# A change to a kernel

A Trainium2 kernel in raw Bass. Each change is traced through the code before it is run; then its result is given, and at the end why.

## The inputs

From the reference program:

~~~python
D_MODEL = 1024
BATCH = 1
SEQ = 512
DEPTH = 1
CHUNK = 128
SGU_HEADS = 8
SGU_HEAD_DIM = D_MODEL // SGU_HEADS
SGU_WIDTH = SGU_HEADS * SGU_HEAD_DIM
POOL_WINDOWS = (2, 4, 8, 16)
POOL_GROUPS = len(POOL_WINDOWS)
POOL_WIDTH = D_MODEL
POOL_GROUP_DIM = POOL_WIDTH // POOL_GROUPS
N_BRANCHES = 2
SPLIT_SGU = 2 * SGU_WIDTH
SPLIT_POOL = SPLIT_SGU + POOL_WIDTH
IN_WIDTH = SPLIT_POOL + N_BRANCHES * D_MODEL
N_EXPERTS = 16
N_EXPERT_GROUPS = 4
EXPERTS_PER_GROUP = N_EXPERTS // N_EXPERT_GROUPS
TOP_K = 2
D_EXPERT = D_MODEL // 2
N_MOD = 6
EPS = 1e-6
kernel_name = 'hybrid_sgu_pool_grouped_moe_adaln'
_drawn_inputs = setup_inputs
def setup_inputs(seed: int = 0) -> dict:
    key = jax.random.key(seed)
    ks = jax.random.split(key, 24)
    f32 = jnp.float32
    nrm = lambda k, shape, s: jax.random.normal(k, shape, f32) * s
    L, D = DEPTH, D_MODEL
    return {
        'x': nrm(ks[0], (BATCH, SEQ, D), 1.0),
        'c': nrm(ks[1], (BATCH, D), 1.0),
        'w_ada': nrm(ks[2], (L, D, N_MOD * D), 0.5 * D ** -0.5),
        'b_ada': nrm(ks[3], (L, N_MOD * D), 0.02),
        'norm_mix_g': 1.0 + nrm(ks[4], (L, D), 0.02),
        'w_in': nrm(ks[5], (L, D, IN_WIDTH), D ** -0.5),
        'v_norm_g': 1.0 + nrm(ks[6], (L, SGU_WIDTH), 0.02),
        'sgu_w': nrm(ks[7], (L, SGU_HEADS, CHUNK, CHUNK), CHUNK ** -0.5),
        'sgu_b': 1.0 + nrm(ks[8], (L, SGU_HEADS, CHUNK), 0.1),
        'pool_w': nrm(ks[9], (L, POOL_GROUPS, POOL_GROUP_DIM, POOL_GROUP_DIM), POOL_GROUP_DIM ** -0.5),
        'pool_scale': 1.0 + nrm(ks[10], (L, POOL_WIDTH), 0.1),
        'w_branch_a': nrm(ks[11], (L, SGU_WIDTH, D), SGU_WIDTH ** -0.5),
        'w_branch_b': nrm(ks[12], (L, POOL_WIDTH, D), POOL_WIDTH ** -0.5),
        'w_out': nrm(ks[13], (L, D, D), D ** -0.5),
        'norm_ffn_g': 1.0 + nrm(ks[14], (L, D), 0.02),
        'router_w': nrm(ks[15], (D, N_EXPERTS), D ** -0.5),
        'router_bias': nrm(ks[16], (N_EXPERTS,), 0.01),
        'w_exp_gate': nrm(ks[17], (L, N_EXPERTS, D, D_EXPERT), D ** -0.5),
        'w_exp_up': nrm(ks[18], (L, N_EXPERTS, D, D_EXPERT), D ** -0.5),
        'w_exp_down': nrm(ks[19], (L, N_EXPERTS, D_EXPERT, D), D_EXPERT ** -0.5),
        'final_norm_g': 1.0 + nrm(ks[20], (D,), 0.02),
    }
def setup_inputs(seed=0):
    import zlib
    import numpy as np
    out = dict(_drawn_inputs(seed))
    spreads = {}
    factors = {'norm_mix_g': 6.159,
     'v_norm_g': 17.753,
     'final_norm_g': 8.116,
     'norm_ffn_g': 8.0,
     'router_bias': 4.248}
    for name, (base, spread) in spreads.items():
        noise = np.random.default_rng([zlib.crc32(name.encode()), seed]).standard_normal(out[name].shape)
        drawn = base * np.exp(spread * noise) if base else spread * noise
        out[name] = jnp.asarray(drawn.astype(out[name].dtype))
    for name, factor in factors.items():
        out[name] = (out[name] * factor).astype(out[name].dtype)
    return out
~~~

## The kernel

This version passes the check below. Parts that the changes do not touch are left out, as marked.

~~~python
from contextlib import ExitStack
import concourse.bass as bass
from concourse import mybir
F32 = mybir.dt.float32
F32R = mybir.dt.float32r
I32 = mybir.dt.int32
ALU = mybir.AluOpType
ACT = mybir.ActivationFunctionType
AX_X = mybir.AxisListType.X
ds = bass.ds
P = 128
SEQ = 512
NT = SEQ // P
D = 1024
ND = D // P
NH = 8
E = 16
EG = 4
FE = D // 2
NF = FE // P
WINDOWS = (2, 4, 8, 16)
EPS = 1e-6
CH = 2048
CC = CH // ND
RING_A = 4
RING = 6
V0, U0, P0, G0, O0 = 0, 4, 8, 12, 28
M0 = 32
RAW_ADA = 8
RAW_V = RAW_ADA
RAW_G = RAW_V + G0
RAW_O = RAW_G + 32
TILES_MAX = E + 8
SKIP = 5000
def tokens_moe_kernel(nc, A, out):
# ... lines 36 to 43 left out
    x_rows = A["x"][0].rearrange("(t p) d -> p t d", p=P)
    out_rows = out[0].rearrange("(t p) d -> p t d", p=P)
    hf_dram = nc.dram_tensor("hf_rows", (SEQ, D), F32, kind="Internal").ap()
    y_dram = nc.dram_tensor("expert_rows", (2 * SEQ + 1, D), F32, kind="Internal").ap()
# ... lines 48 to 50 left out
    with ctx:
        def sb(name, shape, dt=F32):
            return ctx.enter_context(nc.sbuf_tensor(name, shape, dt))
        def sem(name):
            return ctx.enter_context(nc.semaphore(name))
        ps = ctx.enter_context(nc.psum_tensor("ps", [P, 8, 512], F32))
        raw = sb("raw", [P, RING, CH])
        wsplit = sb("wsplit", [P, RING, 2, CH], F32R)
        mx = sb("mx", [P, NT * D])
        tmp = sb("tmp", [P, 2 * D])
        ident = sb("ident", [P, P])
        ones = sb("ones", [P, P])
        before = sb("before", [P, P])
        iota1 = sb("iota1", [P, P])
        router = sb("router", [P, ND, E])
        cols = sb("cols", [P, 32])
        c_silu = sb("c_silu", [P, ND])
        mod_cols = sb("mod_cols", [P, 16])
        gain = sb("gain", [P, ND])
        stats = sb("stats", [P, 32])
        nrm = sb("nrm", [P, 2 * NT])
        inv_count = sb("inv_count", [P, 16])
# ... lines 73 to 85 left out
        with nc.sbuf_tensor("hT", [P, 2, ND, SEQ], F32R) as hT:
            pass
        hgT = sb("hgT", [P, 2, ND, P], F32R)
        aT = sb("aT", [P, 2, NF, P], F32R)
        work = sb("work", [P, 5 * D])
        v = raw[:, 4:6, :].rearrange("p s c -> p (s c)")
        macc_a = raw[:, 4, :]
        macc_b = raw[:, 4:6, :].rearrange("p s c -> p (s c)")
        hf = raw[:, 4:6, :].rearrange("p s (t d) -> p (s t) d", d=D)
        shf, gff = raw[:, 0, 0:D], raw[:, 0, D:2 * D]
        ya = wsplit[:, 2:4, :, :].rearrange("p s a (b n) -> p s (a b) n", n=SEQ)
        yb = wsplit[:, 4:6, :, :].rearrange("p s a (b n) -> p s (a b) n", n=SEQ)
        wnat = tmp[:, D:2 * D]
        wsT = tmp[:, 0:D]
        bsb = tmp[:, D:2 * D]
        rows32 = raw[0:32, 5, D:D + P]
        gm = tmp[:, 0:D]
        hg = work[:, 0:D]
        y = work[:, D:2 * D]
        act_g = work[:, 2 * D:2 * D + FE]
        a_t = work[:, 2 * D + FE:3 * D]
        gf = tmp[:, D:2 * D]
        hfT = work[:, 0:2 * D].rearrange("p (b k m) -> p b k m", b=2, m=P)
        sel = work[:, 3 * D:3 * D + NT * P].rearrange("p (t m) -> p t m", t=NT)
        rt = work[:, 3 * D + NT * P:5 * D]
        gfin = work[:, 4 * D:5 * D]
        rows_in = sem("rows_in")
        x_in = [sem(f"x_in{t}") for t in range(NT)]
        wnat_in, bsb_in, router_in, ba_in, bb_in = map(sem, ("wnat_in", "bsb_in", "router_in", "ba_in", "bb_in"))
        bias_in, wpool_in, gff_in, x_again = map(sem, ("bias_in", "wpool_in", "gff_in", "x_again"))
        landed = [sem(f"landed{s}") for s in range(RING)]
        hi_ready, lo_ready, chunk_used, ada_used, ada_step = map(
            sem, ("hi_ready", "lo_ready", "chunk_used", "ada_used", "ada_step"))
        consts, pool_step, causal, cols_t, cols_ready, c_ready = map(
            sem, ("consts", "pool_step", "causal", "cols_t", "cols_ready", "c_ready"))
        macc_zero, maccb_zero = map(sem, ("macc_zero", "maccb_zero"))
        ws_t, ws_ready, squares, xhat_ready, xT_t, mod_mm, mod_ready, gain_ready = map(
            sem, ("ws_t", "ws_ready", "squares", "xhat_ready", "xT_t", "mod_mm", "mod_ready", "gain_ready"))
        h_aff, h_hi, h_lo = map(sem, ("h_aff", "h_hi", "h_lo"))
        chain = sem("chain")
        v_gelu, v_centred, v_square, v_ready, u_ready = map(
            sem, ("v_gelu", "v_centred", "v_square", "v_ready", "u_ready"))
# ... lines 128 to 143 left out
        x_tiles = mx[:, :].rearrange("p (t d) -> p t d", t=NT)
# ... lines 145 to 151 left out
        def small(n):
            at[0] += n
            return rt[:, at[0] - n:at[0]]
# ... lines 155 to 164 left out
        def mix_hi(act, activation, i):
            for j in range(2):
                m = 2 * (3 - i) + j
                act.wait_ge(mix_mm, 2 * i + j + 1)
                activation(yb[:, 0, m, :], ps[:, 2 * i + j, :], ACT.Copy,
                           scale=cols[:, 24 + m:25 + m]).then_inc(yb_hi, 1)
        def mix_lo(dve, V, i):
            for j in range(2):
                m = 2 * (3 - i) + j
                dve.wait_ge(yb_hi, 2 * i + j + 1)
                V.scalar_tensor_tensor(out=yb[:, 1, m, :], in0=ps[:, 2 * i + j, :], scalar=cols[:, 24 + m:25 + m],
                                       in1=yb[:, 0, m, :].bitcast(F32), op0=ALU.mult,
                                       op1=ALU.subtract).then_inc(yb_lo, 1)
        def turned(act, activation, t):
            act.wait_ge(hf_t, t + 1)
            if t >= 2:
                act.wait_ge(logits_mm, t - 1)
            activation(hfT[:, t % 2, :, :].rearrange("p k m -> p (k m)"), ps[:, 0:2, :].rearrange("p b n -> p (b n)"),
                       ACT.Copy).then_inc(hfT_ready, 1)
        def final(dve, V, step, inv_rms, t):
            dve.wait_ge(fin_sq, t + 1)
            inv_rms(28 + t, 1)
            dve.wait_ge(gfin_in, 16)
            V.scalar_tensor_tensor(out=x_tiles[:, t, :], in0=x_tiles[:, t, :], scalar=stats[:, 28 + t:29 + t],
                                   in1=gfin, op0=ALU.mult, op1=ALU.mult).then_inc(fin_ready, 1)
        block = ctx.enter_context(nc.Block())
        def split_slot(n):
            return n % 2 if n < M0 else (n - M0 + 2) % RING
        def raw_place(n):
            r = RAW_V + n if n < G0 else (RAW_O + n - O0 if n >= O0 else None)
            return r % RING_A, 16 * (r // RING_A + 1)
        def wait_reg(engine, semaphore, value, least=1):
            if not isinstance(value, int):
                value = engine.to_reg(value)
            engine.wait_ge(semaphore, least)
            engine.wait_ge(semaphore, value)
        @block.sync
        def _(sp):
            def load(slot, src, k):
                sp.dma_start(raw[:, slot, :].rearrange("p (k n) -> p k n", k=k), src).then_inc(landed[slot], 16)
            for r in range(RAW_ADA):
                if r >= RING_A:
                    sp.wait_ge(ada_used, r - RING_A + 1)
                load(r % RING_A, w_ada[:, :, r * CC:(r + 1) * CC], ND)
            for n in range(V0, G0):
                if n < RING_A:
                    sp.wait_ge(ada_used, RING_A + n + 1)
                else:
                    sp.wait_ge(lo_ready, n - RING_A + 1)
                if n < U0:
                    half, kh = n // 2, n % 2
                    load(n % RING_A, w_in[:, 4 * kh:4 * kh + 4, D + half * 512:D + half * 512 + 512], 4)
                elif n < P0:
# ... lines 218 to 221 left out
            sp.wait_ge(s_mm, NH)
            sp.dma_start(raw[:, 4, :].rearrange("p (a n) -> p a n", n=256),
                         A["pool_w"][0].rearrange("g (k p) n -> p (g k) n", p=P)).then_inc(wpool_in, 16)
            with sp.Fori(0, 4) as q:
                for j, (w, c0) in enumerate(((w_in, 3 * D), (w_a, 0), (w_in, 4 * D), (w_b, 0))):
                    wait_reg(sp, lo_ready, q * 4 + (P0 + 1 + j))
                    wait_reg(sp, ada_used, q * 4 + (5 + j))
                    load(j, w[:, :, ds(q * CC + c0, CC)], ND)
                for j in range(4):
                    wait_reg(sp, lo_ready, q * 4 + (G0 + 1 + j))
                    load(j, w_ada[:, :, ds(q * (4 * CC) + (2 * D + j * CC), CC)], ND)
            for j in range(4):
                sp.wait_ge(ada_used, RAW_ADA + 12 + j + 1)
                half, kh = j // 2, j % 2
                load(j, w_out[:, 4 * kh:4 * kh + 4, half * 512:half * 512 + 512], 4)
            sp.wait_ge(m_lo, ND)
            sp.dma_start(mx[:, :].rearrange("p (t d) -> p t d", t=NT), x_rows).then_inc(x_again, 16)
            sp.wait_ge(lo_ready, O0 + 1)
            sp.dma_start(gff, A["norm_ffn_g"][0].partition_broadcast(P)).then_inc(gff_in, 16)
# ... lines 241 to 250 left out
            def weights(i, e, e_prev):
                for c in range(RING):
                    wait_reg(sp, lo_ready, i * 6 + (30 + c - 5))
                    if c < 4:
                        w, k0, k = (w_gate if c < 2 else w_up), 4 * (c % 2), 4
                        src = w[ds(e, 1), :, k0:k0 + k, :]
                    else:
                        k0, k = 2 * (c - 4), 2
                        src = w_down[ds(e_prev, 1), :, k0:k0 + k, :]
                    load(c, src.rearrange("a p k f -> (a p) k f"), k)
# ... lines 261 to 274 left out
            for t in range(NT):
                sp.dma_start(raw[:, t, :], y_pairs[t]).then_inc(y_in[t], 16)
            for t in range(NT):
                sp.wait_ge(fin_ready, t + 1)
                sp.dma_start(out_rows[:, t, :], mx[:, t * D:(t + 1) * D]).then_inc(out_done, 16)
            sp.wait_ge(out_done, 16 * NT)
        @block.gpsimd
        def _(pool):
            g = nc.gpsimd
            g.memset(ident[:, :], 0.0)
            g.memset(ones[:, :], 1.0)
            g.memset(macc_a, 0.0).then_inc(macc_zero, 1)
            g.memset(before[:, :], 1.0)
            g.memset(base[:, :], 0.0)
            g.memset(order[:, :, :, :], 1.0)
            g.iota(iota_i[:, :], pattern=[[1, P]], base=1, channel_multiplier=0)
            g.iota(tok_i[:, :], pattern=[[P, NT]], base=0, channel_multiplier=1)
            g.iota(expert_of[:, 0:E], pattern=[[1, E]], base=0, channel_multiplier=0).then_inc(pool_step, 1)
            pool.wait_ge(pool_step, 1)
            g.affine_select(out=ident[:, :], in_=ident[:, :], compare_op=ALU.not_equal, fill=1.0, base=0,
                            pattern=[[-1, P]], channel_multiplier=1).then_inc(consts, 1)
            g.affine_select(out=before[:, :], in_=before[:, :], compare_op=ALU.is_gt, fill=0.0, base=0,
                            pattern=[[1, P]], channel_multiplier=-1)
            g.affine_select(out=order[:, 0, :, :], in_=order[:, 0, :, :], compare_op=ALU.is_gt, fill=0.0, base=0,
                            pattern=[[1, EG], [-1, EG]], channel_multiplier=0)
            g.affine_select(out=order[:, 1, :, :], in_=order[:, 1, :, :], compare_op=ALU.is_gt, fill=0.0, base=0,
                            pattern=[[-1, EG], [1, EG]], channel_multiplier=0)
            g.tensor_copy(iota1[:, :], iota_i[:, :])
            g.tensor_copy(tok_f[:, :], tok_i[:, :]).then_inc(consts, 1)
            pool.wait_ge(wnat_in, 16)
            w_ihj = wnat.rearrange("p (h j) -> p h j", h=NH)
            g.affine_select(out=w_ihj, in_=w_ihj, compare_op=ALU.is_ge, fill=0.0, base=0,
                            pattern=[[0, NH], [-1, P]], channel_multiplier=1).then_inc(causal, 1)
            pool.wait_ge(mix_mm, NH)
            g.memset(macc_b, 0.0).then_inc(maccb_zero, 1)
            pool.wait_ge(maccb_zero, 1)
            pool.dma_start(macc_b[0:1, :], A["b_ada"][:, 2 * D:6 * D]).then_inc(bb_in, 16)
            def gather(j):
                wait_reg(pool, idx_ready, j + 1)
                wait_reg(pool, hg_t, j, 0)
                g.indirect_dma_start(out=hg, out_offset=None, in_=hf_dram,
                                     in_offset=bass.IndirectOffsetOnAxis(ap=tok_idx[:, 0:1], axis=0),
                                     bounds_check=SEQ - 1, oob_is_err=False).then_inc(gathered, 16)
            def scatter(j):
                wait_reg(pool, y_ready, j + 1)
                wait_reg(pool, dest_ready, j + 1)
                g.indirect_dma_start(out=y_dram, out_offset=bass.IndirectOffsetOnAxis(ap=dest_now[:, 0:1], axis=0),
                                     in_=y, in_offset=None, bounds_check=2 * SEQ,
                                     oob_is_err=False).then_inc(scattered, 16)
            pool.wait_ge(hf_saved, 16 * NT)
            pool.wait_ge(logits_mm, NT)
            for j in range(3):
                gather(j)
            scatter(0)
            gather(3)
            with pool.Fori(2, 14) as i:
                scatter(i - 1)
                gather(i + 2)
            pool.wait_ge(tiles_ready, 1)
            tiles = pool.value_load(expert_of[0:1, 31:32], min_val=0, max_val=7) + E
            with pool.Fori(14, tiles - 1) as i:
                scatter(i - 1)
                gather(i + 2)
            scatter(tiles - 2)
            scatter(tiles - 1)
            wait_reg(pool, gathered, tiles * 16 + 16)
            wait_reg(pool, scattered, tiles * 16)
        @block.scalar
        def _(act):
            A_ = nc.scalar.activation
            for i, name in enumerate(("c", "norm_mix_g", "v_norm_g", "pool_scale")):
                act.dma_start(rows32[8 * i:8 * i + 8, :],
                              A[name].rearrange("a (k p) -> (a k) p", p=P)).then_inc(rows_in, 16)
            act.dma_start(x_tiles[:, 0, :], x_rows[:, 0, :]).then_inc(x_in[0], 16)
            act.wait_ge(macc_zero, 1)
            act.dma_start(macc_a[0:1, :], A["b_ada"][:, 0:2 * D]).then_inc(ba_in, 16)
            for t in range(1, NT):
                act.dma_start(x_tiles[:, t, :], x_rows[:, t, :]).then_inc(x_in[t], 16)
            act.dma_start(wnat.rearrange("p (h j) -> p h j", h=NH),
                          A["sgu_w"][0].rearrange("h i j -> i h j")).then_inc(wnat_in, 16)
            act.dma_start(router[:, :, :], A["router_w"].rearrange("(k p) e -> p k e", p=P)).then_inc(router_in, 16)
            act.dma_start(bias_row[:, :], A["router_bias"].partition_broadcast(P)).then_inc(bias_in, 16)
            def hi(n, slot, count, used=None):
                act.wait_ge(landed[slot], count)
                if used is not None:
                    act.wait_ge(chunk_used, used)
                A_(wsplit[:, n, 0, :], raw[:, slot, :], ACT.Copy).then_inc(hi_ready, 1)
            act.wait_ge(cols_ready, 1)
            A_(c_silu[:, :], cols[:, 0:ND], ACT.Silu).then_inc(c_ready, 1)
            for t in range(NT):
                act.wait_ge(x_in[t], 16)
                if t:
                    act.wait_ge(squares, t)
                A_(raw[:, 5, 0:D], x_tiles[:, t, :], ACT.Square, accum_out=stats[:, t:t + 1]).then_inc(squares, 1)
            act.wait_ge(ws_t, 1)
            A_(wsT, ps[:, 6:8, :].rearrange("p b n -> p (b n)"), ACT.Copy).then_inc(ws_ready, 1)
            act.wait_ge(ws_ready, 1)
            act.dma_start(bsb, A["sgu_b"][0].rearrange("h i -> (h i)").partition_broadcast(P)).then_inc(bsb_in, 16)
            for n in (0, 1):
                hi(n % 2, *raw_place(n))
            for k in range(ND):
                act.wait_ge(h_aff, k + 1)
                A_(hT[:, 0, k, :], ps[:, k, :], ACT.Copy).then_inc(h_hi, 1)
            for n in range(V0, G0):
                if n >= 1:
# ... lines 380 to 394 left out
                if U0 <= n < P0:
                    act.wait_ge(chunk_used, n + 1)
                    for m in range(2 * (n - U0), 2 * (n - U0) + 2):
                        if m == 0:
                            act.wait_ge(xT_t, ND)
                        A_(u[:, m, :], ps[:, m, :], ACT.Gelu_apprx_tanh).then_inc(u_ready, 1)
                if n == P0:
                    for h in range(NH):
                        act.wait_ge(ya_f, h + 1)
                        if h == 0:
                            act.wait_ge(v_square, NT)
                        A_(ya[:, 0, h, :], u[:, h, :], ACT.Copy).then_inc(ya_hi, 1)
                if n > P0 + 1:
                    mix_hi(act, A_, n - P0 - 2)
            mix_hi(act, A_, 2)
            mix_hi(act, A_, 3)
            with act.Fori(0, 4) as q:
                def hi_next(j):
                    act.wait_ge(landed[(j + 1) % 4], (q * 2 + (RAW_G // 4 + 1 + (2 if j == 3 else 0))) * 16)
                    act.wait_ge(chunk_used, q * 4 + (G0 + j))
                    A_(wsplit[:, (j + 1) % 2, 0, :], raw[:, (j + 1) % 4, :], ACT.Copy).then_inc(hi_ready, 1)
# ... lines 416 to 443 left out
            def rows_hi(j):
                act.wait_ge(hg_t, j + 1)
                A_(hgT[:, 0, :, :].rearrange("p k m -> p (k m)"), ps[:, 2:4, :].rearrange("p b n -> p (b n)"),
                   ACT.Copy).then_inc(hg_hi, 1)
            def silu(i, gate_used):
                act.wait_ge(chunk_used, gate_used)
                act.wait_ge(a_ready, i)
                A_(act_g, ps[:, 0, :], ACT.Silu).then_inc(silu_ready, 1)
            def results(j, used):
                act.wait_ge(chunk_used, used)
                act.wait_ge(idx_ready, j + 1)
                act.wait_ge(scattered, j * 16)
                A_(y, ps[:, 5:7, :].rearrange("p b n -> p (b n)"), ACT.Copy,
                   scale=row_w[:, ds(j, 1)]).then_inc(y_ready, 1)
            def a_hi(i):
                act.wait_ge(a_trans, i + 1)
                A_(aT[:, 0, :, :].rearrange("p k m -> p (k m)"), ps[:, 4, :], ACT.Copy).then_inc(aT_hi, 1)
            def tile(i, gate_used):
                def hi_c(c):
                    act.wait_ge(landed[c], (i + (2, 2, 3, 3, 2, 2)[c] + (13 if c < 4 else 0)) * 16)
                    act.wait_ge(chunk_used, i * 6 + (31 + c))
                    A_(wsplit[:, c, 0, :], raw[:, c, :], ACT.Copy).then_inc(hi_ready, 1)
# ... lines 466 to 498 left out
        def _(dve):
            V = nc.vector
            steps = [0]
            def step(ins):
                steps[0] += 1
                ins.then_inc(chain, 1)
            def done():
                dve.wait_ge(chain, steps[0])
            def lo(n, slot):
                V.tensor_tensor(wsplit[:, n, 1, :], raw[:, slot, :], wsplit[:, n, 0, :].bitcast(F32),
                                ALU.subtract).then_inc(lo_ready, 1)
            def lo_n(n, slot):
                dve.wait_ge(hi_ready, n + 1)
                lo(split_slot(n), slot)
            def inv_rms(col, n):
                m, yv, sq = stats[:, col:col + n], nrm[:, 0:n], nrm[:, NT:NT + n]
                yi, mi = nrm[:, 0:n].bitcast(I32), m.bitcast(I32)
                step(V.tensor_scalar(m, m, 1.0 / D, EPS, ALU.mult, ALU.add))
                done()
                step(V.tensor_scalar(yi, mi, 1, None, ALU.logical_shift_right))
                done()
                step(V.tensor_scalar(yi, yi, -1.0, float(0x5F3759DF), ALU.mult, ALU.add))
                done()
                for last in (False, False, True):
                    step(V.tensor_tensor(sq, yv, yv, ALU.mult))
                    done()
                    step(V.scalar_tensor_tensor(out=sq, in0=sq, scalar=-0.5, in1=m, op0=ALU.mult, op1=ALU.mult))
                    done()
                    step(V.scalar_tensor_tensor(out=m if last else yv, in0=sq, scalar=1.5, in1=yv,
                                                op0=ALU.add, op1=ALU.mult))
                    done()
            def ada(acc, slot, a):
                for k in range(ND):
                    ins = V.scalar_tensor_tensor(out=acc, in0=raw[:, slot, k * CC:(k + 1) * CC],
                                                 scalar=c_silu[:, k:k + 1], in1=acc, op0=ALU.mult, op1=ALU.add)
                    if k < ND - 1:
                        ins.then_inc(ada_step, 1)
                        dve.wait_ge(ada_step, a * (ND - 1) + (k + 1))
                    else:
                        ins.then_inc(ada_used, 1)
            dve.wait_ge(cols_t, 1)
            V.tensor_copy(cols[:, :], ps[:, 5, 0:32]).then_inc(cols_ready, 1)
            dve.wait_ge(c_ready, 1)
            dve.wait_ge(ba_in, 16)
            for r in range(RAW_ADA):
                dve.wait_ge(landed[r % RING_A], 16 * (r // RING_A + 1))
                ada(macc_a[:, r * CC:(r + 1) * CC], r % RING_A, r)
                if r == 1:
                    dve.wait_ge(squares, NT)
                    inv_rms(0, NT)
                    for t in range(NT):
                        V.tensor_scalar(x_tiles[:, t, :], x_tiles[:, t, :], stats[:, t:t + 1], None,
                                        ALU.mult).then_inc(xhat_ready, 1)
            dve.wait_ge(consts, 2)
            step(V.reciprocal(inv_count[:, :], iota1[:, 0:16]))
            dve.wait_ge(mod_mm, 1)
            step(V.tensor_copy(mod_cols[:, :], ps[:, 7, 0:16]))
            done()
            V.scalar_tensor_tensor(out=gain[:, :], in0=mod_cols[:, 8:16], scalar=1.0, in1=cols[:, 8:16],
                                   op0=ALU.add, op1=ALU.mult).then_inc(gain_ready, 1)
            dve.wait_ge(gain_ready, 1)
            for k in range(ND + 1):
                if k < ND:
                    dve.wait_ge(xT_t, k + 1)
                    V.tensor_scalar(ps[:, k, :], ps[:, k, :], gain[:, k:k + 1], mod_cols[:, k:k + 1],
                                    ALU.mult, ALU.add).then_inc(h_aff, 1)
                if k:
                    dve.wait_ge(h_hi, k)
                    V.tensor_tensor(hT[:, 1, k - 1, :], ps[:, k - 1, :], hT[:, 0, k - 1, :].bitcast(F32),
                                    ALU.subtract).then_inc(h_lo, 1)
                if k == 0:
                    lo_n(0, 0)
                if k == 4:
                    lo_n(1, 1)
            for n in range(V0, G0):
# ... lines 574 to 589 left out
                if n == P0:
                    dve.wait_ge(bsb_in, 16)
                    for h in range(NH):
                        dve.wait_ge(s_mm, h + 1)
# ... lines 594 to 641 left out
            dve.wait_ge(mix_mm, NH)
            dve.wait_ge(bb_in, 16)
            with dve.Fori(0, 4) as q:
                def lo_next(j):
                    dve.wait_ge(hi_ready, q * 4 + (G0 + j + 2))
                    lo((j + 1) % 2, (j + 1) % 4)
                def ada_next(j):
                    dve.wait_ge(landed[j], (q * 2 + (RAW_G // 4 + 2)) * 16)
                    ada(macc_b[:, ds(q * (4 * CC) + j * CC, CC)], j, q * 4 + (RAW_ADA + j))
                lo_next(0)
                ada_next(0)
                lo_next(1)
                dve.wait_ge(chunk_used, q * 4 + (G0 + 2))
                dve.wait_ge(gate_ready, q * 4 + 2)
                for b in range(2):
# ... lines 657 to 667 left out
                for b in range(2):
                    dve.wait_ge(merge_t, q * 2 + (b + 1))
                    dve.wait_ge(merge_a, q * 2 + 2)
                    m_t = merged[:, ds(q * 2 + b, 1), :].rearrange("p a n -> p (a n)")
                    V.tensor_tensor(m_t, ps[:, 6 + b, :], m_t, ALU.add).then_inc(merge_b, 1)
            for k in range(ND):
                dve.wait_ge(m_hi, k + 1)
# ... lines 675 to 695 left out
            def residual(t, half):
                b = 4 * half + t
                step(V.tensor_tensor(ps[:, b, :], ps[:, b, :], gm[:, half * 512:half * 512 + 512], ALU.mult))
                done()
                x_h = x_tiles[:, t, half * 512:half * 512 + 512]
                V.tensor_tensor(x_h, ps[:, b, :], x_h, ALU.add).then_inc(x2_half, 1)
# ... lines 702 to 706 left out
            def normed(t):
                dve.wait_ge(sq2, t + 1)
                inv_rms(24 + t, 1)
                step(V.scalar_tensor_tensor(out=hf[:, t, :], in0=x_tiles[:, t, :], scalar=stats[:, 24 + t:25 + t],
                                            in1=gff, op0=ALU.mult, op1=ALU.mult))
                done()
                V.tensor_tensor(hf[:, t, :], hf[:, t, :], shf, ALU.add).then_inc(hf_ready, 1)
# ... lines 714 to 790 left out
            def select(j, e):
                dve.wait_ge(idx_mm, j)
                for t in range(NT):
                    ins = V.tensor_scalar(sel[:, t, :], iota1[:, :], base[:, ds(j, 1)], pos1[:, t, ds(e, 1)],
                                          ALU.add, ALU.is_equal)
                ins.then_inc(sel_ready, 1)
            def indices(j):
                dve.wait_ge(idx_mm, j + 1)
                dve.wait_ge(gathered, j * 16)
                V.tensor_copy(tok_idx[:, :], ps[:, 7, 0:1])
                V.tensor_copy(row_w[:, ds(j, 1)], ps[:, 7, 1:2])
                V.tensor_scalar(row_dest[:, ds(j, 1)], ps[:, 7, 2:3], float(SKIP), None,
                                ALU.add).then_inc(idx_ready, 1)
            def rows_lo(j):
                dve.wait_ge(hg_hi, j + 1)
                V.tensor_tensor(hgT[:, 1, :, :].rearrange("p k m -> p (k m)"),
                                ps[:, 2:4, :].rearrange("p b n -> p (b n)"),
                                hgT[:, 0, :, :].rearrange("p k m -> p (k m)").bitcast(F32),
                                ALU.subtract).then_inc(hg_lo, 1)
# ... lines 810 to 842 left out
            def hidden(i, up_used):
                dve.wait_ge(silu_ready, i + 1)
                dve.wait_ge(chunk_used, up_used)
                dve.wait_ge(a_trans, i)
                V.tensor_tensor(a_t, ps[:, 1, :], act_g, ALU.mult).then_inc(a_ready, 1)
            def a_lo(i):
                dve.wait_ge(aT_hi, i + 1)
                V.tensor_tensor(aT[:, 1, :, :].rearrange("p k m -> p (k m)"), ps[:, 4, :],
                                aT[:, 0, :, :].rearrange("p k m -> p (k m)").bitcast(F32),
                                ALU.subtract).then_inc(aT_lo, 1)
            def destination(j):
                dve.wait_ge(idx_ready, j + 1)
                dve.wait_ge(scattered, j * 16)
                V.tensor_copy(dest_now[:, :], row_dest[:, ds(j, 1)]).then_inc(dest_ready, 1)
            def tile(i, e2, up_used, prev):
                def lo_c(c):
                    dve.wait_ge(hi_ready, i * 6 + (37 + c))
                    lo(c, c)
# ... lines 861 to 888 left out
            for t in range(NT):
# ... lines 890 to 893 left out
                done()
                V.tensor_tensor(x_tiles[:, t, :], x_tiles[:, t, :], raw[:, t, 0:D], ALU.add).then_inc(fin_x, 1)
                if t:
                    final(dve, V, step, inv_rms, t - 1)
            final(dve, V, step, inv_rms, NT - 1)
        @block.tensor
        def _(pe):
            def three(out, w_hi, w_lo, m_hi_, m_lo_, first, last):
                nc.tensor.matmul(out, w_hi, m_hi_, start=first, stop=False)
                nc.tensor.matmul(out, w_hi, m_lo_, start=False, stop=False)
                return nc.tensor.matmul(out, w_lo, m_hi_, start=False, stop=last)
            pe.wait_ge(consts, 1)
            pe.wait_ge(rows_in, 64)
            nc.tensor.transpose(ps[:, 5, 0:32], rows32, ident[0:32, 0:32]).then_inc(cols_t, 1)
            pe.wait_ge(causal, 1)
            for h in range(NH):
                mm = nc.tensor.transpose(ps[:, 6 + h // 4, (h % 4) * P:(h % 4 + 1) * P], wnat[:, h * P:(h + 1) * P],
                                         ident[:, :])
            mm.then_inc(ws_t, 1)
            pe.wait_ge(xhat_ready, NT)
            for k in range(ND):
                if k == 5:
                    pe.wait_ge(cols_ready, 1)
                if k == 6:
                    pe.wait_ge(ws_ready, 1)
                if k == 7:
                    pe.wait_ge(ada_used, RAW_ADA)
                    for j in range(2 * ND):
                        mm = nc.tensor.matmul(ps[:, 7, j:j + 1], macc_a[:, j * P:(j + 1) * P], ones[:, 0:1],
                                              start=True, stop=True)
                    mm.then_inc(mod_mm, 1)
                    pe.wait_ge(gain_ready, 1)
                for t in range(NT):
                    mm = nc.tensor.transpose(ps[:, k, t * P:(t + 1) * P], x_tiles[:, t, k * P:(k + 1) * P], ident[:, :])
                mm.then_inc(xT_t, 1)
            def wblock(s, part, k, width):
                return wsplit[:, s, part, k * width:(k + 1) * width]
            def by_token(n, stationary, bank):
                s, kh = split_slot(n), n % 2
                for t in range(NT):
                    for k in range(4):
                        kk = 4 * kh + k
                        mm = three(ps[:, bank + t, :],
                                   stationary[:, 0, kk, t * P:(t + 1) * P], stationary[:, 1, kk, t * P:(t + 1) * P],
                                   wblock(s, 0, k, 512), wblock(s, 1, k, 512), kk == 0, kk == ND - 1)
                    if n == O0 + 3 and t < NT - 1:
                        mm.then_inc(o_tile, 1)
                mm.then_inc(chunk_used, 1)
            def by_feature(s, moving, bank):
                for m in range(2):
                    for k in range(ND):
                        col = k * CC + m * P
                        w_hi, w_lo = wsplit[:, s, 0, col:col + P], wsplit[:, s, 1, col:col + P]
                        mm = three(ps[:, bank + m, :], w_hi, w_lo, moving[:, 0, k, :], moving[:, 1, k, :],
                                   k == 0, k == ND - 1)
                mm.then_inc(chunk_used, 1)
            for n in range(V0, U0):
                pe.wait_ge(lo_ready, n + 1)
                pe.wait_ge(h_lo, 4 if n == 0 else ND)
                by_token(n, hT, 4 * (n // 2))
            for n in range(U0, P0):
                pe.wait_ge(lo_ready, n + 1)
                if n < U0 + 2:
                    pe.wait_ge(v_gelu, NT)
                else:
                    pe.wait_ge(v_gelu, 2 * NT)
                by_feature(n % 2, hT, 2 * (n - U0))
            pe.wait_ge(v_ready, NT)
            pe.wait_ge(ws_ready, 1)
            for h in range(NH):
                pe.wait_ge(u_ready, h + 1)
# ... lines 965 to 968 left out
            def mix(i):
                g = 3 - i
                pe.wait_ge(pooled_ready, 2 * i + 2)
                pe.wait_ge(wpool_in, 16)
                for dj in range(2):
                    for k in range(2):
                        col = (2 * g + k) * 256 + dj * P
                        mm = nc.tensor.matmul(ps[:, 2 * i + dj, :], raw[:, 4, col:col + P], pooled[:, i % 2, k, :],
                                              start=(k == 0), stop=(k == 1))
                    mm.then_inc(mix_mm, 1)
# ... lines 979 to 989 left out
                    pe.wait_ge(lo_ready, q * 4 + (G0 + j + 1))
                    pe.wait_ge(yb_lo, 2 * j + 2)
                    by_feature(j % 2, (hT, ya, hT, yb)[j], 2 * j)
            def row(b, bank):
                nc.tensor.matmul(ps[:, bank, :], ones[:, :], macc_b[:, b * 512:(b + 1) * 512],
                                 start=True, stop=True).then_inc(row_mm, 1)
            pe.wait_ge(ada_used, RAW_ADA + 16)
            pe.wait_ge(merge_b, ND)
            for b in range(4):
                row(b, 4 + b)
            for n in range(O0, M0):
                pe.wait_ge(lo_ready, n + 1)
                if n == O0 + 1:
# ... lines 1003 to 1011 left out
                by_token(n, hT, 4 * ((n - O0) // 2))
            pe.wait_ge(router_in, 16)
            for t in range(NT):
                pe.wait_ge(hf_ready, t + 1)
# ... lines 1016 to 1034 left out
            def index(j, e):
                pe.wait_ge(sel_ready, j + 1)
                pe.wait_ge(idx_ready, j)
                for t in range(NT):
                    mm = nc.tensor.matmul(ps[:, 7, 0:3], sel[:, t, :],
                                          info[:, t, ds(e, 1), :].rearrange("p a n -> p (a n)"),
                                          start=(t == 0), stop=(t == NT - 1))
                mm.then_inc(idx_mm, 1)
            def turn(j):
                pe.wait_ge(gathered, j * 16 + 16)
                pe.wait_ge(hg_lo, j)
                for k in range(ND):
                    mm = nc.tensor.transpose(ps[:, 2 + k // 4, (k % 4) * P:(k % 4 + 1) * P],
                                             hg[:, k * P:(k + 1) * P], ident[:, :])
                mm.then_inc(hg_t, 1)
            def gate_up(i, first_chunk, slot0):
                pe.wait_ge(hg_lo, i + 1)
                for c in range(4):
                    pe.wait_ge(lo_ready, first_chunk + (c + 1))
                    for k in range(4):
                        kk = 4 * (c % 2) + k
                        mm = three(ps[:, c // 2, :], hgT[:, 0, kk, :], hgT[:, 1, kk, :],
                                   wblock(slot0 + c, 0, k, 512), wblock(slot0 + c, 1, k, 512), kk == 0, kk == ND - 1)
                    mm.then_inc(chunk_used, 1)
            def down(i, first_chunk):
                pe.wait_ge(aT_lo, i + 1)
                pe.wait_ge(y_ready, i)
                for c in range(2):
                    pe.wait_ge(lo_ready, first_chunk + (c + 1))
                    for k in range(2):
                        for half in range(2):
                            w = 2 * k + half
                            mm = three(ps[:, 5 + half, :], aT[:, 0, 2 * c + k, :], aT[:, 1, 2 * c + k, :],
                                       wblock(4 + c, 0, w, 512), wblock(4 + c, 1, w, 512),
                                       c == 0 and k == 0, c == 1 and k == 1)
                    mm.then_inc(chunk_used, 1)
            def turn_hidden(i):
                pe.wait_ge(a_ready, i + 1)
                pe.wait_ge(aT_lo, i)
                for k in range(NF):
                    mm = nc.tensor.transpose(ps[:, 4, k * P:(k + 1) * P], a_t[:, k * P:(k + 1) * P], ident[:, :])
                mm.then_inc(a_trans, 1)
# ... lines 1077 to 1083 left out
            def tile(i, e2):
                gate_up(i, i * 6 + 30, 0)
                turn(i + 1)
                down(i - 1, i * 6 + 34)
                turn_hidden(i)
                index(i + 2, e2)
# ... lines 1090 to 1101 left out
_INS = ["x", "c", "w_ada", "b_ada", "norm_mix_g", "w_in", "v_norm_g", "sgu_w", "sgu_b", "pool_w", "pool_scale",
        "w_branch_a", "w_branch_b", "w_out", "norm_ffn_g", "router_w", "router_bias",
        "w_exp_gate", "w_exp_up", "w_exp_down", "final_norm_g"]
def kernel(**inputs):
# ... lines 1106 to 1111 left out
    for name in _INS:
        a = _np.ascontiguousarray(inputs[name])
        arrays[f"in_{name}"] = a
        aps[name] = nc.dram_tensor(f"in_{name}", a.shape, _mybir.dt.from_np(a.dtype), kind="ExternalInput").ap()
    out = nc.dram_tensor("out_0", (1, SEQ, D), F32, kind="ExternalOutput").ap()
# ... lines 1117 to 1120 left out
~~~

## The check

Each version is built for the chip and then run in the instruction-level simulator with its race detector on. The run must end, and the outputs must be finite and agree with the reference within bounds. A version can fail by a data race, a semaphore race, a deadlock, NaN or inf, wrong values, a read of memory that it has not written, or a refusal by the build. The simulator fills memory that was never written with NaN and refuses most reads of bytes that still belong to an earlier tile.

## Change 1, to the kernel above

~~~diff
--- before.py
+++ after.py
@@ -63,7 +63,7 @@
         before = sb("before", [P, P])
         iota1 = sb("iota1", [P, P])
         router = sb("router", [P, ND, E])
-        cols = sb("cols", [P, 32])
+        cols = sb("cols", [P, 48])
         c_silu = sb("c_silu", [P, ND])
         mod_cols = sb("mod_cols", [P, 16])
         gain = sb("gain", [P, ND])
@@ -89,7 +89,9 @@
         aT = sb("aT", [P, 2, NF, P], F32R)
         work = sb("work", [P, 5 * D])
         v = raw[:, 4:6, :].rearrange("p s c -> p (s c)")
-        macc_a = raw[:, 4, :]
+        ada_prod = raw[:, 4, :].rearrange("p (k n) -> p k n", k=ND)
+        macc_a = work[:, 0:RAW_ADA // 2 * CC]
+        mod_row = work[0:1, 2 * D:2 * D + CC]
         macc_b = raw[:, 4:6, :].rearrange("p s c -> p (s c)")
         hf = raw[:, 4:6, :].rearrange("p s (t d) -> p (s t) d", d=D)
         shf, gff = raw[:, 0, 0:D], raw[:, 0, D:2 * D]
@@ -98,7 +100,7 @@
         wnat = tmp[:, D:2 * D]
         wsT = tmp[:, 0:D]
         bsb = tmp[:, D:2 * D]
-        rows32 = raw[0:32, 5, D:D + P]
+        rows_c = raw[0:48, 5, D:D + P]
         gm = tmp[:, 0:D]
         hg = work[:, 0:D]
         y = work[:, D:2 * D]
@@ -111,14 +113,14 @@
         gfin = work[:, 4 * D:5 * D]
         rows_in = sem("rows_in")
         x_in = [sem(f"x_in{t}") for t in range(NT)]
-        wnat_in, bsb_in, router_in, ba_in, bb_in = map(sem, ("wnat_in", "bsb_in", "router_in", "ba_in", "bb_in"))
+        wnat_in, bsb_in, router_in, bb_in = map(sem, ("wnat_in", "bsb_in", "router_in", "bb_in"))
         bias_in, wpool_in, gff_in, x_again = map(sem, ("bias_in", "wpool_in", "gff_in", "x_again"))
         landed = [sem(f"landed{s}") for s in range(RING)]
         hi_ready, lo_ready, chunk_used, ada_used, ada_step = map(
             sem, ("hi_ready", "lo_ready", "chunk_used", "ada_used", "ada_step"))
         consts, pool_step, causal, cols_t, cols_ready, c_ready = map(
             sem, ("consts", "pool_step", "causal", "cols_t", "cols_ready", "c_ready"))
-        macc_zero, maccb_zero = map(sem, ("macc_zero", "maccb_zero"))
+        maccb_zero, mod_used, mod_row_ready = map(sem, ("maccb_zero", "mod_used", "mod_row_ready"))
         ws_t, ws_ready, squares, xhat_ready, xT_t, mod_mm, mod_ready, gain_ready = map(
             sem, ("ws_t", "ws_ready", "squares", "xhat_ready", "xT_t", "mod_mm", "mod_ready", "gain_ready"))
         h_aff, h_hi, h_lo = map(sem, ("h_aff", "h_hi", "h_lo"))
@@ -202,13 +204,15 @@
         def _(sp):
             def load(slot, src, k):
                 sp.dma_start(raw[:, slot, :].rearrange("p (k n) -> p k n", k=k), src).then_inc(landed[slot], 16)
+            def first_used(r):
+                sp.wait_ge(mod_used if r % 2 else ada_used, r // 2 + 1)
             for r in range(RAW_ADA):
                 if r >= RING_A:
-                    sp.wait_ge(ada_used, r - RING_A + 1)
+                    first_used(r - RING_A)
                 load(r % RING_A, w_ada[:, :, r * CC:(r + 1) * CC], ND)
             for n in range(V0, G0):
                 if n < RING_A:
-                    sp.wait_ge(ada_used, RING_A + n + 1)
+                    first_used(RING_A + n)
                 else:
                     sp.wait_ge(lo_ready, n - RING_A + 1)
                 if n < U0:
@@ -225,13 +229,13 @@
             with sp.Fori(0, 4) as q:
                 for j, (w, c0) in enumerate(((w_in, 3 * D), (w_a, 0), (w_in, 4 * D), (w_b, 0))):
                     wait_reg(sp, lo_ready, q * 4 + (P0 + 1 + j))
-                    wait_reg(sp, ada_used, q * 4 + (5 + j))
+                    wait_reg(sp, ada_used, q * 4 + (1 + j))
                     load(j, w[:, :, ds(q * CC + c0, CC)], ND)
                 for j in range(4):
                     wait_reg(sp, lo_ready, q * 4 + (G0 + 1 + j))
                     load(j, w_ada[:, :, ds(q * (4 * CC) + (2 * D + j * CC), CC)], ND)
             for j in range(4):
-                sp.wait_ge(ada_used, RAW_ADA + 12 + j + 1)
+                sp.wait_ge(ada_used, RAW_ADA // 2 + 12 + j + 1)
                 half, kh = j // 2, j % 2
                 load(j, w_out[:, 4 * kh:4 * kh + 4, half * 512:half * 512 + 512], 4)
             sp.wait_ge(m_lo, ND)
@@ -283,7 +287,6 @@
             g = nc.gpsimd
             g.memset(ident[:, :], 0.0)
             g.memset(ones[:, :], 1.0)
-            g.memset(macc_a, 0.0).then_inc(macc_zero, 1)
             g.memset(before[:, :], 1.0)
             g.memset(base[:, :], 0.0)
             g.memset(order[:, :, :, :], 1.0)
@@ -343,12 +346,11 @@
         def _(act):
             A_ = nc.scalar.activation
             for i, name in enumerate(("c", "norm_mix_g", "v_norm_g", "pool_scale")):
-                act.dma_start(rows32[8 * i:8 * i + 8, :],
+                act.dma_start(rows_c[8 * i:8 * i + 8, :],
                               A[name].rearrange("a (k p) -> (a k) p", p=P)).then_inc(rows_in, 16)
-            act.dma_start(x_tiles[:, 0, :], x_rows[:, 0, :]).then_inc(x_in[0], 16)
-            act.wait_ge(macc_zero, 1)
-            act.dma_start(macc_a[0:1, :], A["b_ada"][:, 0:2 * D]).then_inc(ba_in, 16)
-            for t in range(1, NT):
+            act.dma_start(rows_c[32:48, :],
+                          A["b_ada"][:, 0:2 * D].rearrange("a (k p) -> (a k) p", p=P)).then_inc(rows_in, 16)
+            for t in range(NT):
                 act.dma_start(x_tiles[:, t, :], x_rows[:, t, :]).then_inc(x_in[t], 16)
             act.dma_start(wnat.rearrange("p (h j) -> p h j", h=NH),
                           A["sgu_w"][0].rearrange("h i j -> i h j")).then_inc(wnat_in, 16)
@@ -367,9 +369,14 @@
                     act.wait_ge(squares, t)
                 A_(raw[:, 5, 0:D], x_tiles[:, t, :], ACT.Square, accum_out=stats[:, t:t + 1]).then_inc(squares, 1)
             act.wait_ge(ws_t, 1)
-            A_(wsT, ps[:, 6:8, :].rearrange("p b n -> p (b n)"), ACT.Copy).then_inc(ws_ready, 1)
+            A_(wsT, ps[:, 5:7, :].rearrange("p b n -> p (b n)"), ACT.Copy).then_inc(ws_ready, 1)
             act.wait_ge(ws_ready, 1)
             act.dma_start(bsb, A["sgu_b"][0].rearrange("h i -> (h i)").partition_broadcast(P)).then_inc(bsb_in, 16)
+            for i in range(RAW_ADA // 2):
+                act.wait_ge(mod_used, i + 1)
+                if i:
+                    act.wait_ge(mod_mm, i)
+                A_(mod_row, ps[0:1, 7, CC:2 * CC], ACT.Copy).then_inc(mod_row_ready, 1)
             for n in (0, 1):
                 hi(n % 2, *raw_place(n))
             for k in range(ND):
@@ -537,13 +544,18 @@
                     else:
                         ins.then_inc(ada_used, 1)
             dve.wait_ge(cols_t, 1)
-            V.tensor_copy(cols[:, :], ps[:, 5, 0:32]).then_inc(cols_ready, 1)
+            V.tensor_copy(cols[:, :], ps[:, 7, 32:80]).then_inc(cols_ready, 1)
             dve.wait_ge(c_ready, 1)
-            dve.wait_ge(ba_in, 16)
-            for r in range(RAW_ADA):
+            for i in range(RAW_ADA // 2):
+                r = 2 * i
                 dve.wait_ge(landed[r % RING_A], 16 * (r // RING_A + 1))
-                ada(macc_a[:, r * CC:(r + 1) * CC], r % RING_A, r)
-                if r == 1:
+                step(V.tensor_tensor(ada_prod, raw[:, r % RING_A, :].rearrange("p (k n) -> p k n", k=ND),
+                                     c_silu[:, :].unsqueeze(2).broadcast_to([P, ND, CC]), ALU.mult))
+                done()
+                V.tensor_reduce(macc_a[:, i * CC:(i + 1) * CC], ada_prod.rearrange("p k n -> p n k"), AX_X,
+                                ALU.add).then_inc(ada_used, 1)
+                dve.wait_ge(ada_used, i + 1)
+                if i == 0:
                     dve.wait_ge(squares, NT)
                     inv_rms(0, NT)
                     for t in range(NT):
@@ -551,8 +563,8 @@
                                         ALU.mult).then_inc(xhat_ready, 1)
             dve.wait_ge(consts, 2)
             step(V.reciprocal(inv_count[:, :], iota1[:, 0:16]))
-            dve.wait_ge(mod_mm, 1)
-            step(V.tensor_copy(mod_cols[:, :], ps[:, 7, 0:16]))
+            dve.wait_ge(mod_mm, RAW_ADA // 2)
+            step(V.tensor_tensor(mod_cols[:, :], ps[:, 7, 0:16], cols[:, 32:48], ALU.add))
             done()
             V.scalar_tensor_tensor(out=gain[:, :], in0=mod_cols[:, 8:16], scalar=1.0, in1=cols[:, 8:16],
                                    op0=ALU.add, op1=ALU.mult).then_inc(gain_ready, 1)
@@ -647,7 +659,7 @@
                     lo((j + 1) % 2, (j + 1) % 4)
                 def ada_next(j):
                     dve.wait_ge(landed[j], (q * 2 + (RAW_G // 4 + 2)) * 16)
-                    ada(macc_b[:, ds(q * (4 * CC) + j * CC, CC)], j, q * 4 + (RAW_ADA + j))
+                    ada(macc_b[:, ds(q * (4 * CC) + j * CC, CC)], j, q * 4 + j)
                 lo_next(0)
                 ada_next(0)
                 lo_next(1)
@@ -903,29 +915,57 @@
                 nc.tensor.matmul(out, w_hi, m_lo_, start=False, stop=False)
                 return nc.tensor.matmul(out, w_lo, m_hi_, start=False, stop=last)
             pe.wait_ge(consts, 1)
-            pe.wait_ge(rows_in, 64)
-            nc.tensor.transpose(ps[:, 5, 0:32], rows32, ident[0:32, 0:32]).then_inc(cols_t, 1)
+            pe.wait_ge(rows_in, 80)
+            nc.tensor.transpose(ps[:, 7, 32:80], rows_c, ident[0:48, 0:48]).then_inc(cols_t, 1)
+            def mod_row_products(i):
+                r = 2 * i + 1
+                pe.wait_ge(landed[r % RING_A], 16 * (r // RING_A + 1))
+                if i == 0:
+                    pe.wait_ge(c_ready, 1)
+                    pe.wait_ge(cols_ready, 1)
+                else:
+                    pe.wait_ge(mod_row_ready, i)
+                for k in range(ND):
+                    mm = nc.tensor.matmul(ps[0:1, 7, CC:2 * CC], c_silu[:, k:k + 1],
+                                          raw[:, r % RING_A, k * CC:(k + 1) * CC], start=(k == 0), stop=(k == ND - 1))
+                mm.then_inc(mod_used, 1)
+            def mod_columns(i):
+                pe.wait_ge(ada_used, i + 1)
+                pe.wait_ge(mod_row_ready, i + 1)
+                for m in range(2):
+                    nc.tensor.matmul(ps[:, 7, 4 * i + m:4 * i + m + 1],
+                                     macc_a[:, i * CC + m * P:i * CC + (m + 1) * P], ones[:, 0:1],
+                                     start=True, stop=True)
+                for m in range(2):
+                    mm = nc.tensor.matmul(ps[:, 7, 4 * i + 2 + m:4 * i + 3 + m], mod_row[:, m * P:(m + 1) * P],
+                                          ones[0:1, 0:1], start=True, stop=True)
+                mm.then_inc(mod_mm, 1)
+            def x_turn(k):
+                for t in range(NT):
+                    mm = nc.tensor.transpose(ps[:, k, t * P:(t + 1) * P], x_tiles[:, t, k * P:(k + 1) * P],
+                                             ident[:, :])
+                mm.then_inc(xT_t, 1)
+            mod_row_products(0)
             pe.wait_ge(causal, 1)
             for h in range(NH):
-                mm = nc.tensor.transpose(ps[:, 6 + h // 4, (h % 4) * P:(h % 4 + 1) * P], wnat[:, h * P:(h + 1) * P],
+                mm = nc.tensor.transpose(ps[:, 5 + h // 4, (h % 4) * P:(h % 4 + 1) * P], wnat[:, h * P:(h + 1) * P],
                                          ident[:, :])
             mm.then_inc(ws_t, 1)
+            mod_columns(0)
+            mod_row_products(1)
             pe.wait_ge(xhat_ready, NT)
-            for k in range(ND):
-                if k == 5:
-                    pe.wait_ge(cols_ready, 1)
-                if k == 6:
-                    pe.wait_ge(ws_ready, 1)
-                if k == 7:
-                    pe.wait_ge(ada_used, RAW_ADA)
-                    for j in range(2 * ND):
-                        mm = nc.tensor.matmul(ps[:, 7, j:j + 1], macc_a[:, j * P:(j + 1) * P], ones[:, 0:1],
-                                              start=True, stop=True)
-                    mm.then_inc(mod_mm, 1)
-                    pe.wait_ge(gain_ready, 1)
-                for t in range(NT):
-                    mm = nc.tensor.transpose(ps[:, k, t * P:(t + 1) * P], x_tiles[:, t, k * P:(k + 1) * P], ident[:, :])
-                mm.then_inc(xT_t, 1)
+            for k in range(5):
+                x_turn(k)
+            mod_columns(1)
+            mod_row_products(2)
+            pe.wait_ge(ws_ready, 1)
+            x_turn(5)
+            x_turn(6)
+            mod_columns(2)
+            mod_row_products(3)
+            mod_columns(3)
+            pe.wait_ge(gain_ready, 1)
+            x_turn(7)
             def wblock(s, part, k, width):
                 return wsplit[:, s, part, k * width:(k + 1) * width]
             def by_token(n, stationary, bank):
@@ -933,6 +973,8 @@
                 for t in range(NT):
                     for k in range(4):
                         kk = 4 * kh + k
+                        if n == V0 and t == 0:
+                            pe.wait_ge(h_lo, k + 1)
                         mm = three(ps[:, bank + t, :],
                                    stationary[:, 0, kk, t * P:(t + 1) * P], stationary[:, 1, kk, t * P:(t + 1) * P],
                                    wblock(s, 0, k, 512), wblock(s, 1, k, 512), kk == 0, kk == ND - 1)
@@ -949,7 +991,8 @@
                 mm.then_inc(chunk_used, 1)
             for n in range(V0, U0):
                 pe.wait_ge(lo_ready, n + 1)
-                pe.wait_ge(h_lo, 4 if n == 0 else ND)
+                if n:
+                    pe.wait_ge(h_lo, ND)
                 by_token(n, hT, 4 * (n // 2))
             for n in range(U0, P0):
                 pe.wait_ge(lo_ready, n + 1)
@@ -993,7 +1036,7 @@
             def row(b, bank):
                 nc.tensor.matmul(ps[:, bank, :], ones[:, :], macc_b[:, b * 512:(b + 1) * 512],
                                  start=True, stop=True).then_inc(row_mm, 1)
-            pe.wait_ge(ada_used, RAW_ADA + 16)
+            pe.wait_ge(ada_used, RAW_ADA // 2 + 16)
             pe.wait_ge(merge_b, ND)
             for b in range(4):
                 row(b, 4 + b)
~~~

### Trace

1. The diff in order:
 - `cols` grows to 48 columns (+64 bytes). `ada_prod` is raw slot 4 viewed (8,256), `macc_a` is `work[:, 0:1024]`, and `mod_row` is `work[0:1, 2048:2304]`.
 - `rows32` becomes `rows_c` (48 rows of slot 5). `ba_in` and `macc_zero` go; `mod_used` and `mod_row_ready` come.
 - Sync: `first_used`, and `ada_used` thresholds lowered by 4. GpSimd: the `macc_a` memset goes. Scalar: the bias rows load into `rows_c[32:48]`, `wsT` reads banks 5:7, and a four-trip `mod_row` copy from bank 7 is added.
 - Vector: four product-and-reduce trips replace eight `ada` calls, the bias is added in `mod_cols`, and `ada_next` counts from 0.
 - Tensor: `cols` transposes into bank 7, columns 32:80. New functions are `mod_row_products`, `mod_columns` and `x_turn`. `h_lo` waits become per k in chunk V0, and `row` waits for 20.

2. Storage. `hT` is opened and closed before `hgT`, `aT` and `work`. Floats per partition are 2·8·512 = 8192 for `hT` against 2048 + 1024 + 5120 = 8192 for the three, so they appear to lie over it. `macc_a` is then at floats 3072–4095, which is `hT[:,0,6:8,:]`, and `mod_row` starts at 5120, inside `hT[:,1,2,:]`. Can an `hT` write reach live values? The first write waits `h_aff`, which follows `gain_ready`, which follows `mod_mm >= 4`. That count comes from the last matmul of `mod_columns(3)`, and the Trainium skill says matmuls complete in program order, so every read of both views is over. `rt` and `sel` begin at `work` float 3072 or later, clear of both. Aliases in lines 73–85 and 128–151 are left out.

3. Columns. Five DMAs give `rows_in` 80, matching the wait. `b_ada[:, 0:2048]` makes 16 rows of 128, so `cols[:,32+k]` holds bias k·128+p, the layout of `mod_cols`. The transpose takes 48 partitions with a 48×48 identity to [128,48]. Square writes only `raw[:,5,0:D]`, beside `rows_c`.

4. The ring on Sync. Loads 0–3 start free.
 - r=4 waits `ada_used>=1`: trip 0 read slot 0 before its reduce.
 - r=5 waits `mod_used>=1` (slot 1), r=6 `ada_used>=2`, r=7 `mod_used>=2`.
 - n=0..3 call `first_used(4..7)`: ada 3, mod 3, ada 4, mod 4.
 Each matches the reader of that slot. Consumers wait 16 then 32, and `raw_place(0)` still gives slot 0 at 48.

5. Vector trips. The product writes slot 4 under `step`/`done`; the reduce waits on that chain and increments `ada_used`, and `dve.wait_ge(ada_used, i + 1)` precedes the next overwrite of slot 4. Output `macc_a[:, 256i:256i+256]` ends at 1024. `c_silu` is covered by `c_ready`. The reduce reads innermost step 256, a legal along-partition step. The helpers `unsqueeze` and `broadcast_to`, and the positional order of `tensor_reduce`, do not show up elsewhere in the printed lines. `AX_X` has no other printed use, so its use there is left out.

6. Later `ada_used` counts. The first phase leaves 4. In the Fori at q=0 the thresholds are 1..4, met; q=1 has 5..8, one for each `ada_next` of q=0; q=3 has 13..16. After the loop come 17..20, and `row` waits 20 = 4+16. `ada_step` now starts at zero: a=0 gives 1..7, a=1 gives 8..14, and a=15 ends at 112. The first phase no longer increments it, so the rebase agrees.

7. Can the engines lock? Scalar does `c_silu`, the squares, `ws_t`, then the `mod_row` loop.
 - PE: products(0) needs `landed[1]>=16` and `c_ready`; the weight transposes raise `ws_t`; columns(0) needs `ada_used>=1` and `mod_row_ready>=1`. Scalar reaches that copy after `ws_t`, already raised.
 - products(1) needs `mod_row_ready>=1`; Scalar trip 1 needs `mod_used>=2` and `mod_mm>=1`, both earlier on PE.
 - columns(1) and products(2) need count 2. products(3) needs `landed[3]>=32`, whose load waits only `mod_used>=2`. columns(3) needs 4.
 - Vector trip 0 waits for the squares, which depend on Scalar alone; trips 1–3 wait on `landed[2]`, `landed[0]`, `landed[2]`.
 - Scalar then enters `hi(0)`, `hi(1)`, whose loads need at most ada 3 and mod 3.
 No cycle appears.

8. Bank 7, where the Trainium skill warns that two engines in one bank and quadrant raise a collision.
 - Transposed `cols` are read by Vector; products(0) waits `cols_ready`.
 - Scalar copies `ps[0:1,7,256:512]` after `mod_used`. Meanwhile PE uses banks 5–6 (weights), or 0–4 (x_turn), or 5–6 again, and each return to bank 7 is `mod_columns(i)` with `pe.wait_ge(mod_row_ready, i + 1)`.
 - Vector reads columns 0:16 at `mod_mm>=4`, when PE stands at `gain_ready` and Scalar has finished its four copies. `x_turn(7)` follows `gain_ready`.
 All accesses alternate under semaphores.

9. Does a `start=True` spoil a group or older columns? By the Trainium skill it clears bits of bank × quadrant, not data. Each eight-matmul product group runs with nothing interleaved, and each column is a single start/stop matmul. Columns from earlier trips keep their data.

10. Arithmetic. Chunk r covers mod columns 2r and 2r+1. Even r=2i goes to 4i, 4i+1; odd goes to 4i+2, 4i+3. The ones matmul sums `macc_a` over partitions. The [1,128] stationary times [1,1] turns the row into a column. The bias comes in once, in `mod_cols`. All operands are fp32, with one PSUM input on Vector. The overwrite of `mod_row` at trip i waits `mod_mm>=i`.

11. Banks 5 and 6: `wsT` reads them after `ws_t`; `x_turn(5)` and `x_turn(6)` sit behind `ws_ready`. `xT_t` still rises in order of k.

12. The looser start of V0. Previously `h_lo>=4` covered banks 0–3. At t=0 only bank 0 is written, and `h_lo>=1` means Vector and, through `h_hi`, Scalar are done with it. kk=k reads only `hT` columns finished by `h_lo>=k+1`. At t=1 the count is already 4, so banks 1–3 are free. Vector's path to `h_lo` needs nothing from this PE work.

13. Removed waits: `macc_zero` and `ba_in` guarded the old accumulator's zero and bias. The reduce writes every element of the new one, so nothing is read unwritten. `maccb_zero` still guards `macc_b`.

14. Weighing: no fault turned up. The riskiest new access is Scalar's read of bank 7 between PE groups, closed by `pe.wait_ge(mod_row_ready, i + 1)`; next is V0's early start, closed by `pe.wait_ge(h_lo, k + 1)`. The remaining doubt is in left-out lines and builder call forms. The forecast is a pass.

Verdict before the run: it passes the check (chance of passing: 88 in 100).

### Result

The version passed the check.

## Why change 1 passed

A near version deadlocked:

~~~text
DeadlockException: Deadlock detected!
simulate(): machine quiescent with 41 timeline(s) still parked — deadlock:
  core 0 I-1156: parked on SemWait { wait: SyncWait { sync_type: semaphore, id: 138, ant_name: Some("mod_mm"), wait_mode: sem_ge_imm, wait_value: Some(4), wait_reg: None }, receive_overhead_ns: 7 }
  core 0 I-2444: parked on SemWait { wait: SyncWait { sync_type: semaphore, id: 132, ant_name: Some("mod_row_ready"), wait_mode: sem_ge_imm, wait_value: Some(1), wait_reg: None }, receive_overhead_ns: 29 }
  core 0 I-442: parked on SemWait { wait: SyncWait { sync_type: semaphore, id: 156, ant_name: Some("mix_mm"), wait_mode: sem_ge_imm, wait_val
~~~

From that version to this one:

~~~diff
--- before.py
+++ after.py
@@ -947,5 +947,4 @@
                 mm.then_inc(xT_t, 1)
             mod_row_products(0)
-            mod_columns(0)
             pe.wait_ge(causal, 1)
             for h in range(NH):
@@ -953,4 +952,5 @@
                                          ident[:, :])
             mm.then_inc(ws_t, 1)
+            mod_columns(0)
             mod_row_products(1)
             pe.wait_ge(xhat_ready, NT)
~~~

The place most easily broken is the PE instruction order around `mod_columns(0)`. It waits `pe.wait_ge(mod_row_ready, i + 1)`, that is 1. Scalar raises that count only after `act.wait_ge(ws_t, 1)`, the `wsT` copy and `act.wait_ge(ws_ready, 1)`. `ws_t` is raised only by the last weight transpose on PE.

In this version the call stands below `mm.then_inc(ws_t, 1)`, so PE has issued everything Scalar needs before it parks. In the near version the call stood above the transposes. PE then waited for a count that Scalar could raise only after PE moved on.

The message fits: I-2444 is parked on `mod_row_ready` >= 1, likely that PE wait, and I-1156 on `mod_mm` >= 4, likely Vector's wait `dve.wait_ge(mod_mm, RAW_ADA // 2)`. The other listed wait, on `mix_mm`, is downstream. The printed part of the message, which breaks off after three of 41 timelines, does not name the engines or show Scalar's parked wait on `ws_t`.

The deciding rule comes from the code: an engine runs its stream in order, so a wait must not precede, on its own engine, an increment on which its release depends. The later pairs obey it: products(i) precedes columns(i), and `mod_mm` i precedes Scalar's trip i.

On a chip. No chip run of this version is shown, and a pass in the simulator leaves that open.

The trace in hindsight. The forecast was right. Step 7 decided it, by following `ws_t` to `mod_row_ready`.

Step 7 is false in two phrases. "whose load waits only `mod_used>=2`": Sync runs in order, so load 7 also stands behind r=6's `ada_used` >= 2. "which depend on Scalar alone": Scalar first waits `cols_ready`, which needs PE's transpose and Vector's copy. Neither closes a cycle.

Step 8 is false in "Meanwhile PE uses banks 5–6 (weights)": Scalar's first row copy follows `ws_t`, so the weight transposes are over and PE is parked in `mod_columns(0)`.

Step 2's aliases and step 5's call forms rested on left-out lines; the pass settles both for the simulator and the build only.

To carry over. When work that ping-pongs between two engines is slotted into an existing instruction stream, follow each new wait through the other engine's whole preceding stream, and check that every increment needed there from the waiting engine is issued earlier on it.
